# A change to a kernel

A Trainium2 kernel in raw Bass. Each change is traced through the code before it is run; then its result is given, and at the end why.

## The inputs

From the reference program:

~~~python
D_MODEL = 1024
BATCH = 1
SEQ = 512
DEPTH = 2
MEM_LEN = 256
GROUP_WIDTH = D_MODEL // 2
N_GROUPS = 4
MIX_WIDTH = N_GROUPS * GROUP_WIDTH
SWA_HEADS = 8
SWA_KV_HEADS = 2
SWA_HEAD_DIM = GROUP_WIDTH // SWA_HEADS
WINDOW = 128
REL_BUCKETS = 32
REL_MAX_DIST = 128
GDN_HEADS = 4
GDN_HEAD_DIM = GROUP_WIDTH // GDN_HEADS
GDN_CONV = 4
GDN_CHUNK = 64
MLA_HEADS = 4
MLA_NOPE_DIM = 128
MLA_ROPE_DIM = 64
MLA_V_DIM = GROUP_WIDTH // MLA_HEADS
MLA_Q_RANK = D_MODEL // 4
MLA_KV_RANK = D_MODEL // 8
ROPE_THETA = 10000.0
Q_BLOCK = 128
MEM_HEADS = 4
MEM_HEAD_DIM = GROUP_WIDTH // MEM_HEADS
RMS_EPS = 1e-6
NEG_INF = -1e30
IN_SPLITS = (
    SWA_HEADS * SWA_HEAD_DIM,
    SWA_KV_HEADS * SWA_HEAD_DIM,
    SWA_KV_HEADS * SWA_HEAD_DIM,
    GROUP_WIDTH,
    3 * GROUP_WIDTH,
    GDN_HEADS,
    GDN_HEADS,
    GROUP_WIDTH,
    MLA_Q_RANK,
    MLA_KV_RANK,
    MLA_ROPE_DIM,
    GROUP_WIDTH,
    MEM_HEADS * MEM_HEAD_DIM,
    GROUP_WIDTH,
)
D_IN = sum(IN_SPLITS)
~~~

The reference program's inputs, by name, type and shape:

~~~text
x: float32 [1, 512, 1024]
mem: float32 [1, 256, 1024]
positions: int32 [1, 512]
rel_bias: float32 [32, 8]
norm_pre: float32 [2, 1024]
norm_post: float32 [2, 1024]
w_in: float32 [2, 1024, 5320]
attn_sinks: float32 [2, 8]
gdn_conv_w: float32 [2, 4, 1536]
gdn_a_log: float32 [2, 4]
gdn_dt_bias: float32 [2, 4]
gdn_norm: float32 [2, 128]
mla_q_norm: float32 [2, 256]
mla_kv_norm: float32 [2, 128]
mla_w_uq: float32 [2, 256, 768]
mla_w_ukv: float32 [2, 128, 1024]
mem_norm: float32 [2, 1024]
mem_w_kv: float32 [2, 1024, 1024]
w_out: float32 [2, 2048, 1024]
~~~

## The kernel

This version passes the check below. Parts that the changes do not touch are left out, as marked.

~~~python
from contextlib import ExitStack
import itertools
import math
import numpy as np
import concourse.bass as bass
from concourse import mybir
F32 = mybir.dt.float32
F32R = mybir.dt.float32r
BF16 = mybir.dt.bfloat16
I32 = mybir.dt.int32
ALU = mybir.AluOpType
ACT = mybir.ActivationFunctionType
AX = mybir.AxisListType
P = 128
S, D, DEPTH, MEM = 512, 1024, 2, 256
T = S // P
KD = D // P
GW = D // 2
NH = 4
SWA_H, SWA_D = 8, 64
NOPE, ROPE = 128, 64
BUCKETS, MAX_DIST = 32, 128
CH = 64
# ... lines 24 to 27 left out
FB = 512
CONV = 4
OFF = {}
_at = 0
for _n, _w in (("a_q", 512), ("a_k", 128), ("a_v", 128), ("a_z", 512), ("b_q", 512), ("b_k", 512),
               ("b_v", 512), ("b_ab", 8), ("b_z", 512), ("c_q", 256), ("c_kv", 128), ("c_kr", 64),
               ("c_z", 512), ("d_q", 512), ("d_z", 512)):
    OFF[_n] = _at
    _at += _w
D_IN = _at
CONST_AT = {}
# ... lines 39 to 41 left out
    cols = []
# ... lines 43 to 59 left out
    half = BUCKETS // 2
# ... lines 61 to 65 left out
CONSTS = constants()
WC = KD * P
RAW_SLOTS, SPLIT_SLOTS = 4, 2
OUT_K = list(range(12, 16)) + list(range(4, 8)) + list(range(8, 12)) + list(range(0, 4))
MIX_SLOTS = 4
# ... lines 71 to 76 left out
GROUPS = [("D", h) for h in range(NH)] + [("C", h) for h in range(NH)] + [("A", blk) for blk in range(T)]
# ... lines 78 to 81 left out
LN_EXP = "natural_log_exp_and_others"
SCALE = {"D": float(P) ** -0.5, "C": float(NOPE + ROPE) ** -0.5, "A": 1.0}
def attention(units, fillers=()):
    steps, fillers = [], list(fillers)
    n = len(units)
    for i in range(n + 4):
# ... lines 88 to 95 left out
        if i >= 4:
            u = units[i - 4]
            if u == LAST_UNIT[GROUP_OF[u]]:
                steps.append(("pv", GROUP_OF[u]))
# ... lines 100 to 107 stand in the diff
STEPS += [("ab", 0), ("square", ("l2.", 0)), ("square", ("l2.", 1)), ("av", 0), ("ab_turn", 0), ("l2", 0),
          ("square", ("l2.", 2)), ("log_decay", 0), ("av_turn", 0), ("l2", 1), ("square", ("l2.", 3)),
          ("l2", 2), ("square", ("l2.", 4)), ("cum", 0), ("l2", 3)]
# ... lines 111 to 118 left out
for _n in range(S // CH):
    STEPS += [("state_v", _n)] + ([("gate", f"{'bc'[_n // 4]}_z.{_n % 4}")] if _n else []) + [("state_o", _n)]
STEPS += [("square", ("on", 0)), ("square", ("on", 1)), ("proj", "c_q.0"), ("delta_out", 0), ("square", ("on", 2)),
          ("proj", "c_q.1"), ("delta_out", 1), ("square", ("on", 3)), ("proj", "ckv"), ("delta_out", 2), ("square", ("c", 0)),
          ("proj", "ak"), ("delta_out", 3), ("square", ("c", 1)), ("rope", "k"), ("c_norm", 0), ("square", ("c", 2)),
          ("proj", "a_q.0"), ("c_norm", 1), ("proj", "a_q.1")]
# ... lines 125 to 135 stand in the diff
    for _c in {"proj": [_i], "gate": [_i], "mv": [f"mv.{_i}"], "av": ["av"], "ab": ["ab"], "out": [f"out.{_i}"],
               "rope": ["kr", "krs"] if _i == "k" else [],
# ... lines 138 to 143 stand in the diff
        "params": lambda: [("params", "A")],
        "xt": lambda: [(f"xt{i}.{kk}", "V") for kk in range(2)],
# ... lines 146 to 186 left out
    for kind, i in STEPS:
# ... lines 188 to 194 left out
        elif kind in ("l2", "qg", "delta_out", "c_norm"):
# ... lines 196 to 198 left out
TH_AT = {name: i for i, (name, _) in enumerate(TH)}
def sq_uses():
    uses = []
    for kind, i in STEPS:
# ... lines 203 to 207 left out
SQ_AT = {name: i for i, (name, _) in enumerate(SQ)}
N_PARAM_ROWS = KD + KD + 2 + 1 + 1 + 12 * CONV
PRE, MEMN, CQN, CKVN, GDNN, CONVW = 0, KD, 2 * KD, 2 * KD + 2, 2 * KD + 3, 2 * KD + 4
class Memory:
    def __init__(self, nc, ctx):
        def sb(name, shape, dt=F32):
            return ctx.enter_context(nc.sbuf_tensor(name, shape, dt))
        self.consts = sb("consts", [P, CONSTS.shape[1]])
        self.x = sb("x_rows", [P, T, D])
        self.h_hi = sb("h_hi", [P, KD, S], F32R)
        self.h_lo = sb("h_lo", [P, KD, S], F32R)
        self.w_raw = sb("w_raw", [P, RAW_SLOTS, WC])
        self.w_hi = sb("w_hi", [P, SPLIT_SLOTS, WC], F32R)
        self.w_lo = sb("w_lo", [P, SPLIT_SLOTS, WC], F32R)
        self.mix = sb("mix", [P, 16, S])
# ... lines 223 to 226 left out
        self.sq = sb("sq", [P, 2, S])
        self.prow = sb("param_rows", [N_PARAM_ROWS, P])
        self.pcol = sb("param_cols", [P, N_PARAM_ROWS])
# ... lines 230 to 235 stand in the diff
        n = int(np.prod(shape))
        v = self.arena[:, at:at + n]
        if len(shape) == 2:
            v = v.rearrange("p (a b) -> p a b", b=shape[1])
        elif len(shape) == 3:
            v = v.rearrange("p (a b c) -> p a b c", b=shape[1], c=shape[2])
        return v
    def const(self, name):
        at, n = CONST_AT[name]
# ... lines 245 to 255 stand in the diff
    SLAB = 64
    PER = 16
# ... lines 258 to 261 left out
    memT = m.mix[:, 8:12, :].rearrange("p k s -> p (k s)").rearrange("p (k c) -> p k c", k=KD)
    posi = hs[:, 0:512].bitcast(I32)
    posf = hs[:, 512:1024]
    wini = hs[:, 1024:1280].bitcast(I32)
    winf = hs[:, 1280:1536]
    ang, kk, red = hs[:, 1536:2048], hs[:, 2048:2560], hs[:, 2560:3072]
# ... lines 268 to 276 stand in the diff
        @block.sync
        def _(sp):
            sp.dma_start(m.consts[:, :], consts[:, :]).then_inc(s_const, 16)
            sp.dma_start(memr, mem[0].rearrange("(t p) d -> p t d", p=P)).then_inc(s_mem, 16)
# ... lines 281 to 302 stand in the diff
            n = 0
            for half in range(2):
                for g in range(1 - half, 4):
                    pool.wait_ge(s_free, first + last[(half, g)] + 1)
# ... lines 307 to 318 left out
        def _(act):
            act.wait_ge(s_mem, 16)
            for t in range(2):
                act.activation(junk, memr[:, t, :], ACT.Square, accum_out=ss[:, t:t + 1]).then_inc(s_stat, 1)
                act.wait_ge(s_stat, t + 1)
            act.wait_ge(s_const, 16)
            act.activation(lg, ss, ACT.Ln, scale=1.0 / D, bias=m.const("eps")).then_inc(s_stat, 1)
            act.wait_ge(s_stat, 3)
            act.activation(rs, lg, ACT.Exp, scale=-0.5).then_inc(s_mact, 1)
            act.wait_ge(s_trig, 1)
# ... lines 329 to 334 stand in the diff
            def link(ins):
                chain[0] += 1
                ins.then_inc(s_chain, 1)
                dve.wait_ge(s_chain, chain[0])
            dve.wait_ge(s_pos, 80)
# ... lines 340 to 350 left out
            def make_steps(sl):
# ... lines 352 to 354 left out
                lo = 32 if sl < 2 else 0
                for a in ((32, 64), (64, 128)) if lo else ((0, 128),):
                    ins = dve.scalar_tensor_tensor(
# ... lines 358 to 382 left out
            for t in range(2):
                dve.tensor_scalar(memr[:, t, :], memr[:, t, :], rs[:, t:t + 1], None, ALU.mult).then_inc(s_xs, 1)
            made = 1
            for i, task in enumerate(tasks):
                bank = m.ps[:, i % BANKS, :]
                if task[0] == "mem":
                    _, mt, kh = task
                    dve.wait_ge(s_fill, i + 1)
# ... lines 391 to 396 stand in the diff
                    made += 1
                dve.wait_ge(s_fill, i + 1)
                k0 = (sl % 2) * SLAB + part * PER
                dve.tensor_reduce(stage[:, 2 * g + sl // 2 - 1, :, k0:k0 + PER].rearrange("p h k -> p k h"),
                                  bank[:, 0:PER * 24].rearrange("p (k s h) -> p k h s", s=3, h=8),
                                  AX.X, ALU.add).then_inc(s_free, 1)
        @block.tensor
        def _(pe):
            pe.wait_ge(s_const, 16)
            for i, task in enumerate(tasks):
                bank = m.ps[:, i % BANKS, :]
                if i >= BANKS:
                    pe.wait_ge(s_free, i - BANKS + 1)
                if task[0] == "mem":
                    _, mt, kh = task
                    pe.wait_ge(s_xs, mt + 1)
                    for k in range(4):
                        last = pe.transpose(bank[:, k * P:(k + 1) * P], memr[:, mt, (4 * kh + k) * P:(4 * kh + k + 1) * P],
# ... lines 415 to 420 stand in the diff
                pe.wait_ge(s_steps, sl + 1)
                for k in range(PER):
                    last = pe.matmul(bank[:, 24 * k:24 * (k + 1)], steps[sl % 2][32 * g:32 * g + 32, part * PER + k, :],
# ... lines 424 to 438 stand in the diff
    dqT = m.view(9216, NH, S)
    ptD = m.view(11264, 2, 2, S)
# ... lines 441 to 460 left out
    uqr = m.mix[:, 3, :].rearrange("p (k b c) -> p k b c", k=2, b=2)
    ukv = m.arena[:, 13824:14848].rearrange("p (h c) -> p h c", h=NH)
# ... lines 463 to 474 stand in the diff
    gdiff, eg, ed, nbeg, vbs = (sm[:, 224 + 16 * i:240 + 16 * i] for i in range(5))
    gle = sm[:, 304:336].rearrange("p (t h c) -> p t h c", t=T, h=NH)
    ss2, lg2, rs2 = sm[:, 336:344], sm[:, 344:348], sm[:, 348:352]
    def th4(ap):
        return ap.rearrange("p (t h) -> p t h", t=T)
    def weights(name):
        return w[name][bass.ds(l, 1)]
    def done(name):
        who, n = freed(TASK_AT[name])
        return (s_act if who == "A" else s_dve), n
    def filled(name):
        return s_fill, TASK_AT[name] + 1
    def th_free(i):
        name, by = TH[i - 2]
        return done(name) if by == "bank" else used(name)
    def used(name):
        return s_thused, sum(by == "th" for _, by in TH[:TH_AT[name] + 1])
    def bank(name):
        return m.ps[:, TASK_AT[name] % BANKS, :]
# ... lines 494 to 498 left out
    def mix_ready(n):
# ... lines 500 to 502 left out
        return done({0: f"pv{len(GROUPS) - 1}", 2: f"pv{k - 4}", 3: f"pv{k - 12}"}[k // 4])
    def prob_of(u):
# ... lines 505 to 581 stand in the diff
                if kind == "solve_a":
                    lv, t = i
                    pool.wait_ge(*done(f"br{t}"))
                    if lv:
                        pool.wait_ge(*filled(f"p{(lv - 1, t)}"))
# ... lines 587 to 591 left out
        def _(pe):
            ident, ones = m.const("ident"), m.const("ones")
            def open_bank(name):
                i = TASK_AT[name]
                if i >= BANKS:
                    who, n = freed(i - BANKS)
                    pe.wait_ge(s_act if who == "A" else s_dve, n)
# ... lines 599 to 605 stand in the diff
                    pe.wait_ge(*before_lo)
                yield hi, other_lo
            def project(out, chunk, rhs_hi, rhs_lo, before_lo=None):
                n = 0
                for wt, rhs in passes(chunk, rhs_hi, rhs_lo, before_lo):
                    for k in range(KD):
                        last = pe.matmul(out, wt[:, k, :], rhs[:, k, :], start=(n == 0), stop=(n == 3 * KD - 1))
                        n += 1
                return last
# ... lines 615 to 621 stand in the diff
                    for kk in range(2):
                        b = open_bank(f"xt{i}.{kk}")
                        for k in range(4):
                            last = pe.transpose(b[:, k * P:(k + 1) * P], xs[:, i, (4 * kk + k) * P:(4 * kk + k + 1) * P], ident)
                        last.then_inc(s_fill, 1)
                elif kind in ("proj", "gate", "conv"):
# ... lines 628 to 635 stand in the diff
                elif kind == "mv":
                    if i == 0:
                        for mt in range(2):
# ... lines 639 to 645 stand in the diff
                            b = bank(f"mv{mt}")
                            pe.matmul(b, mem_hi[:, 2 * i + k, ms], hi[:, k, :], start=(i == 0 and k == 0), stop=False)
# ... lines 648 to 878 left out
                elif kind == "out":
                    if i == 0:
                        for t in range(T):
                            for n in range(2):
# ... lines 883 to 889 stand in the diff
                        for n in range(2):
                            b, c = bank(f"y{t}.{n}"), slice(n * FB, (n + 1) * FB)
# ... lines 892 to 899 left out
        def _(act):
            chain = [0]
            def link(ins):
                chain[0] += 1
                ins.then_inc(s_actc, 1)
                act.wait_ge(s_actc, chain[0])
            eps = m.const("eps")
            def tanh_half(src, name, first_wait):
                at = TH_AT[name]
# ... lines 909 to 927 left out
            def inv_root(task, name, scale):
                at = TH_AT[name]
# ... lines 930 to 934 left out
            def load_uq():
                act.dma_start(uq, weights("mla_w_uq").rearrange("a (k p) c -> p (a k) c", p=P)).then_inc(s_uq, 16)
                for k in range(2):
                    src = weights("mla_w_uq")[:, k * P:(k + 1) * P, :].rearrange("a p (h c) -> p (a h) c", h=NH)
                    swapped, plain = (x[:, k, :, :].rearrange("p b c -> p (b c)").rearrange("p (h c) -> p h c", h=NH) for x in (uqs, uqr))
                    for half in range(2):
                        c0 = NOPE + 32 * (1 - half)
                        act.dma_start(swapped[:, :, 32 * half:32 * half + 32], src[:, :, c0:c0 + 32]).then_inc(s_uq, 16)
                    act.dma_start(plain, src[:, :, NOPE:NOPE + ROPE]).then_inc(s_uq, 16)
                act.dma_start(ukv.rearrange("p h c -> p (h c)"), weights("mla_w_ukv").rearrange("a p c -> p (a c)")).then_inc(s_uq, 16)
            def load_bias(blk):
                lo = P if blk == 0 else 0
                act.dma_start(bias[:, blk % 2, :, lo:2 * P], bias_dram[blk, :, :, lo:2 * P]).then_inc(s_bias[blk % 2], 16)
            def copy(task, dst, src, scale=1.0):
                act.wait_ge(*filled(task))
# ... lines 950 to 972 stand in the diff
                    b = bank(f"proj {i}")
                    if group == "mk":
                        copy(f"proj {i}", mkT[:, j, :], b[:, 0:MEM])
                    else:
                        dst = {"d_q": dqT[:, j, :], "c_q": craw[:, min(j, 1), :], "ckv": craw[:, 2, :], "ak": akT,
# ... lines 978 to 1076 left out
                elif kind == "qg":
                    at = TH_AT[f"qg{i}"]
# ... lines 1079 to 1092 left out
                elif kind in ("qn", "kn", "cv"):
                    if (kind, i) == ("kn", 0):
                        act.wait_ge(s_mixB, NH)
                    dst = {"qn": qnT, "kn": knT, "cv": cvr}[kind][:, i, :]
# ... lines 1097 to 1122 stand in the diff
        def _(dve):
            chain = [0]
            def link(ins):
                chain[0] += 1
                ins.then_inc(s_dvec, 1)
                dve.wait_ge(s_dvec, chain[0])
            def th(name):
                at = TH_AT[name]
# ... lines 1131 to 1144 left out
            def l2_scale(j):
                t = th(f"l2{j}")
                dve.scalar_tensor_tensor(out=qkvT[:, j, :], in0=qkvT[:, j, :], scalar=0.5 * (float(P) ** -0.5 if j < 4 else 1.0),
                                         in1=t, op0=ALU.mult, op1=ALU.mult).then_inc(s_thused, 1)
            def delta_gate(h):
                t = th(f"delta_out{h}")
                dve.scalar_tensor_tensor(out=oT[:, h, :], in0=oT[:, h, :], scalar=col(GDNN), in1=t,
                                         op0=ALU.mult, op1=ALU.mult).then_inc(s_thused, 1)
                dve.wait_ge(*used(f"delta_out{h}"))
                dve.wait_ge(*done(f"gate b_z.{h}"))
# ... lines 1155 to 1171 stand in the diff
                                          over_free(m.pcol[:, PRE + 4 * kk:PRE + 4 * kk + 4]), ALU.mult).then_inc(s_dve, 1)
                elif kind == "h_split":
                    dve.wait_ge(*filled("mv1"))
                    for t in range(T):
                        tc = slice(t * P, (t + 1) * P)
                        dve.wait_ge(s_hhi, t + 1)
                        dve.tensor_tensor(m.h_lo[:, :, tc], hf[:, :, tc], m.h_hi[:, :, tc], ALU.subtract).then_inc(s_hlo, 1)
# ... lines 1179 to 1335 left out
                elif kind == "rope":
                    dst = krT if i == "k" else qrT[:, i, :]
# ... lines 1338 to 1340 left out
                    dve.tensor_tensor(prob_ca[:, 0, :], bank(f"ropes{i}"), m.sinT[:, :], ALU.mult).then_inc(s_dve, 1)
                    dve.wait_ge(*done(f"ropes{i}"))
                    dve.tensor_tensor(dst, dst, prob_ca[:, 0, :], ALU.add).then_inc(s_rope, 1)
                    dve.wait_ge(s_rope, ["k", 0, 1].index(i) + 1)
                elif kind == "mix_split":
                    dve.wait_ge(s_xhi, i + 1)
# ... lines 1347 to 1354 stand in the diff
                        for n in range(2):
                            c = slice(n * FB, (n + 1) * FB)
                            dve.scalar_tensor_tensor(out=ytmp[:, n, :], in0=bank(f"y{t}.{n}"), scalar=rs2[:, t:t + 1], in1=gpost[:, c],
                                                     op0=ALU.mult, op1=ALU.mult).then_inc(s_dve, 1)
                        for n in range(2):
# ... lines 1360 to 1374 stand in the diff
              "y_sum_ready", "y_rstd_ready"]
def program(nc, ins, out):
    with ExitStack() as ctx:
        m = Memory(nc, ctx)
        bias_dram = nc.dram_tensor("swa_bias", (T, P, SWA_H, 2 * P), F32, kind="Internal").ap()
        sems = [m._sem(n) for n in LAYER_SEMS]
        w = {n: ins[n] for n in ("norm_pre", "norm_post", "w_in", "attn_sinks", "gdn_conv_w", "gdn_a_log", "gdn_dt_bias",
# ... lines 1382 to 1388 stand in the diff
                @block.gpsimd
                def _(pool):
# ... lines 1391 to 1400 left out
def kernel(**inputs):
# ... lines 1402 to 1406 left out
    arrays, args = {}, {}
# ... lines 1408 to 1410 left out
        args[name] = nc.dram_tensor(f"in_{name}", a.shape, _mybir.dt.from_np(a.dtype), kind="ExternalInput").ap()
    arrays["in_consts"] = CONSTS
    args["consts"] = nc.dram_tensor("in_consts", CONSTS.shape, _mybir.dt.float32, kind="ExternalInput").ap()
# ... lines 1414 to 1417 left out
~~~

## The check

Each version is built for the chip and then run in the instruction-level simulator with its race detector on. The run must end, and the outputs must be finite and agree with the reference within bounds. A version can fail by a data race, a semaphore race, a deadlock, NaN or inf, wrong values, a read of memory that it has not written, or a refusal by the build. The simulator fills memory that was never written with NaN and refuses most reads of bytes that still belong to an earlier tile.

## Change 1, to the kernel above

~~~diff
--- before.py
+++ after.py
@@ -100,8 +100,7 @@
     return steps + fillers
 def mixed(*runs):
     return [x for row in itertools.zip_longest(*runs) for x in row if x is not None]
-STEPS = [("params", 0)]
-STEPS += mixed([("proj", f"mk.{h}") for h in range(NH)], [("xt", t) for t in range(T)])
+STEPS = mixed([("proj", f"mk.{h}") for h in range(NH)], [("xt", t) for t in range(T)])
 STEPS += [("mv", c) for c in range(NH)] + [("h_split", 0)]
 STEPS += [("proj", f"d_q.{h}") for h in range(NH)] + [("gate", f"d_z.{j}") for j in range(4)]
 STEPS += attention(range(0, 8), [("conv", j) for j in range(12)])
@@ -125,11 +124,12 @@
 STEPS += [("qn", h) for h in range(NH)] + [("kn", h) for h in range(NH)] + [("cv", t) for t in range(T)]
 STEPS += [("rope", 0), ("rope", 1)]
 STEPS += [("proj", f"a_q.{j}") for j in range(2, 4)] + [("gate", f"a_z.{j}") for j in range(4)]
+STEPS += [("params", 0)]
 STEPS += attention(range(8, 40))
 STEPS += [("mix_split", n) for n in range(MIX_SLOTS)]
 for _n in range(16):
-    STEPS += [("out", _n)] + ([("mix_split", _n + MIX_SLOTS)] if _n + MIX_SLOTS < 16 else [])
-STEPS += [("residual", 0)]
+    STEPS += [("out", _n)] + ([("mix_split", _n + MIX_SLOTS)] if _n + MIX_SLOTS < 16 else []) + ([("memory", 0)] if _n == 12 else [])
+STEPS += [("residual", t) for t in range(T + 2)]
 CHUNKS, CHUNK_USER = [], {}
 for _s in STEPS:
     _kind, _i = _s
@@ -138,6 +138,8 @@
                "conv": [f"b_{'qkv'[_i // 4 % 3]}.{_i % 4}"] if _kind == "conv" else []}.get(_kind, []):
         CHUNKS.append(_c)
         CHUNK_USER[_c] = _s
+CHUNK_USER["out.15"] = ("residual", 2)
+assert len(CHUNKS) % RAW_SLOTS == 0
 def tasks_of(step):
     kind, i = step
     return {
@@ -230,6 +232,10 @@
         self.stat = sb("stat", [P, 5, 2 * len(UNITS)])
         self.small = sb("small", [P, 352])
         self.arena = sb("arena", [P, 17920])
+        self.alog, self.dtb, self.sink = self.small[:, 12:16], self.small[:, 16:20], self.small[:, 20:28]
+        self.ss, self.lg, self.rstd = (self.small[:, 4 * i:4 * i + 4] for i in range(3))
+        self.mem_hi, self.mem_lo = (self.h_lo[:, 4 * i:4 * i + 4, :].rearrange("p k s -> p (k s)").rearrange(
+            "p (k c) -> p k c", k=KD) for i in range(2))
         self.ps = ctx.enter_context(nc.psum_tensor("ps", [P, BANKS, FB], F32))
         self._sem = lambda name: ctx.enter_context(nc.semaphore(name))
     def view(self, at, *shape):
@@ -245,11 +251,55 @@
         return self.consts[:, at:at + n]
 def heads(ap):
     return ap.rearrange("p (h c) -> p h c", h=NH)
-def prologue(nc, m, ctx, args, bias_dram, mem_dram):
+def pieces(w, l, name, slot):
+    def weights(src):
+        return w[src][bass.ds(l, 1)]
+    group, j = (name.split(".") + ["0"])[:2]
+    j = int(j)
+    n = 8 if name == "ab" else P
+    grid = slot[:, 0:KD * n].rearrange("p (k c) -> p k c", k=KD)
+    def cols(c0, n, at, src="w_in"):
+        return grid[:, :, at:at + n], weights(src)[:, :, c0:c0 + n].rearrange("a (k p) c -> p (a k) c", p=P)
+    if group == "mk":
+        return [cols(j * P, P, 0, "mem_w_kv")]
+    if group == "mv":
+        return [(slot.rearrange("p (k c) -> p k c", k=2),
+                 weights("mem_w_kv")[:, 2 * j * P:2 * (j + 1) * P, GW:2 * GW].rearrange("a (k p) c -> p (a k) c", p=P))]
+    if group == "ckv":
+        return [cols(OFF["c_kv"], P, 0)]
+    if group == "kr":
+        return [cols(OFF["c_kr"], ROPE, ROPE * i) for i in range(2)]
+    if group == "krs":
+        return [cols(OFF["c_kr"] + 32 * (1 - i % 2), 32, 32 * i) for i in range(4)]
+    if group in ("ak", "av", "ab"):
+        return [cols(OFF[{"ak": "a_k", "av": "a_v", "ab": "b_ab"}[group]], n, 0)]
+    if group in ("a_q", "a_z"):
+        return [cols(OFF[group] + 256 * half + 64 * j, 64, 64 * half) for half in range(2)]
+    if group == "out":
+        k = OUT_K[j]
+        if k < 4:
+            return [(slot[64 * half:64 * half + 64, :],
+                     weights("w_out")[:, 256 * half + 64 * k:256 * half + 64 * k + 64, :].rearrange("a p c -> (a p) c"))
+                    for half in range(2)]
+        return [(slot, weights("w_out")[:, k * P:(k + 1) * P, :].rearrange("a p c -> (a p) c"))]
+    return [cols(OFF[group] + j * P, P, 0)]
+def load_rows(eng, m, w, l, sem):
+    for name, at, n in (("norm_pre", PRE, KD), ("mem_norm", MEMN, KD), ("mla_q_norm", CQN, 2), ("mla_kv_norm", CKVN, 1),
+                        ("gdn_norm", GDNN, 1)):
+        eng.dma_start(m.prow[at:at + n, :], w[name][bass.ds(l, 1)].rearrange("a (k p) -> (a k) p", p=P)).then_inc(sem, 16)
+    eng.dma_start(m.prow[CONVW:CONVW + 12 * CONV, :],
+                  w["gdn_conv_w"][bass.ds(l, 1)].rearrange("a t (j p) -> (a t j) p", p=P)).then_inc(sem, 16)
+def load_scalars(eng, m, w, l, sem):
+    for dst, name in ((m.alog, "gdn_a_log"), (m.dtb, "gdn_dt_bias"), (m.sink, "attn_sinks")):
+        eng.dma_start(dst, w[name][bass.ds(l, 1)].partition_broadcast(P).rearrange("p a c -> p (a c)")).then_inc(sem, 16)
+def prologue(nc, m, w, ctx, args, bias_dram, mem_dram):
     x, mem, positions, rel_bias, consts = args
     sem = m._sem
     s_const, s_x, s_mem, s_pos, s_rb, s_bias_out = (sem(n) for n in (
         "const_in", "x_in", "mem_in", "pos_in", "rb_in", "bias_out"))
+    s_rows, s_scal, s_chunk, s_hi, s_rest, s_memhi = (sem(n) for n in (
+        "pro_rows_in", "pro_scalars_in", "pro_chunks_in", "pro_w_rounded", "pro_w_split", "pro_mem_rounded"))
+    s_pcol, s_gained = sem("pro_cols_ready"), sem("pro_mem_gained")
     s_chain, s_stat, s_mact, s_xs, s_steps, s_fill, s_free, s_trig, s_tab, s_sel, s_delta, s_zero, s_posf = (sem(n) for n in (
         "pro_chain", "mem_sums", "mem_rstd", "mem_scaled", "steps_ready", "pro_filled", "pro_freed",
         "angles_ready", "trig_ready", "masked", "delta_ready", "rb_zero", "posf_ready"))
@@ -268,9 +318,11 @@
     ang2 = hs[:, 3072:3584]
     rb, rbp, dl, r1, r2 = (hs[:, 3584 + 8 * i:3592 + 8 * i] for i in range(5))
     parts = hs[:, 3640:3652].bitcast(BF16)
-    junk = m.w_raw[:, 0, :]
-    ss, lg, rs = m.small[:, 0:2], m.small[:, 2:4], m.small[:, 4:6]
+    mem_gained = m.mix[:, 12:16, :].rearrange("p k s -> p (k s)").rearrange("p (k c) -> p k c", k=KD)
+    junk = m.sq[:, :, :].rearrange("p a s -> p (a s)")
+    ss, lg, rs = m.small[:, 32:34], m.small[:, 34:36], m.small[:, 36:38]
     tasks = [("mem", mt, kh) for mt in range(2) for kh in range(2)]
+    tasks += [("params",)]
     first = len(tasks)
     tasks += [("bias", sl, g, part) for sl in range(4) for g in range(1 if sl < 2 else 0, 4) for part in range(SLAB // PER)]
     with nc.Block() as block:
@@ -281,22 +333,30 @@
             sp.dma_start(posi, positions[0:1, :].partition_broadcast(P).rearrange("p a s -> p (a s)")).then_inc(s_pos, 16)
             for g in range(4):
                 lo = max(g - 1, 0) * P
-                w = P if g == 0 else 2 * P
-                sp.dma_start(wini[32 * g:32 * g + 32, 2 * P - w:2 * P],
-                             positions[0:1, lo:lo + w].partition_broadcast(32).rearrange("p a s -> p (a s)")).then_inc(s_pos, 16)
+                n = P if g == 0 else 2 * P
+                sp.dma_start(wini[32 * g:32 * g + 32, 2 * P - n:2 * P],
+                             positions[0:1, lo:lo + n].partition_broadcast(32).rearrange("p a s -> p (a s)")).then_inc(s_pos, 16)
             sp.wait_ge(s_zero, 2)
             for g in range(4):
                 sp.dma_start(rb[32 * g:32 * g + 32, :], rel_bias[:, :]).then_inc(s_rb, 16)
                 sp.dma_start(rbp[32 * g + 1:32 * g + 32, :], rel_bias[0:BUCKETS - 1, :]).then_inc(s_rb, 16)
+            load_rows(sp, m, w, 0, s_rows)
+            for i in range(RAW_SLOTS):
+                for dst, src in pieces(w, 0, CHUNKS[i], m.w_raw[:, i, :]):
+                    sp.dma_start(dst, src).then_inc(s_chunk, 16)
+            load_scalars(sp, m, w, 0, s_scal)
             sp.dma_start(m.x[:, :, :], x[0].rearrange("(t p) d -> p t d", p=P)).then_inc(s_x, 16)
-            sp.wait_ge(s_x, 16)
-            sp.wait_ge(s_free, first)
+            sp.wait_ge(s_free, first - 1)
             sp.dma_start(mem_dram[:, :, :], memT).then_inc(s_x, 16)
             sp.wait_ge(s_x, 32)
+            sp.wait_ge(s_scal, 3 * 16)
         @block.gpsimd
         def _(pool):
             pool.memset(rbp, 0.0).then_inc(s_zero, 1)
             pool.memset(m.pad[:, :, 0:CONV - 1], 0.0).then_inc(s_zero, 1)
+            for i in range(SPLIT_SLOTS):
+                pool.wait_ge(s_hi, i + 1)
+                pool.tensor_tensor(m.w_lo[:, i, :], m.w_raw[:, i, :], m.w_hi[:, i, :], ALU.subtract).then_inc(s_rest, 1)
             last = {}
             for i, (_, sl, g, part) in enumerate(tasks[first:]):
                 last[(sl // 2, g)] = i
@@ -329,6 +389,20 @@
             act.activation(m.cosT[:, :], ang2, ACT.Sin).then_inc(s_tab, 1)
             act.wait_ge(s_trig, 2)
             act.activation(m.sinT[:, :], ang, ACT.Sin).then_inc(s_tab, 1)
+            act.wait_ge(s_chunk, RAW_SLOTS * 16)
+            for i in range(SPLIT_SLOTS):
+                act.activation(m.w_hi[:, i, :], m.w_raw[:, i, :], ACT.Copy).then_inc(s_hi, 1)
+            act.wait_ge(s_x, 16)
+            for t in range(T):
+                act.activation(junk, m.x[:, t, :], ACT.Square, accum_out=m.ss[:, t:t + 1]).then_inc(s_stat, 1)
+                act.wait_ge(s_stat, 4 + t)
+            act.activation(m.lg, m.ss, ACT.Ln, scale=1.0 / D, bias=m.const("eps")).then_inc(s_stat, 1)
+            act.wait_ge(s_stat, 4 + T)
+            act.activation(m.rstd, m.lg, ACT.Exp, scale=-0.5).then_inc(s_stat, 1)
+            act.wait_ge(s_fill, first)
+            act.activation(m.pcol[:, :], m.ps[:, first - 1, 0:N_PARAM_ROWS], ACT.Copy).then_inc(s_pcol, 1)
+            act.wait_ge(s_gained, 1)
+            act.activation(m.mem_hi, mem_gained, ACT.Copy).then_inc(s_memhi, 1)
         @block.vector
         def _(dve):
             chain = [0]
@@ -391,6 +465,14 @@
                     dve.tensor_copy(memT[:, 4 * kh:4 * kh + 4, mt * P:(mt + 1) * P],
                                     bank.rearrange("p (k c) -> p k c", k=4)).then_inc(s_free, 1)
                     continue
+                if task[0] == "params":
+                    dve.wait_ge(s_pcol, 1)
+                    gain = m.pcol[:, MEMN:MEMN + KD].unsqueeze(2).to_broadcast([P, KD, MEM])
+                    dve.wait_ge(s_free, i)
+                    dve.tensor_tensor(mem_gained, memT, gain, ALU.mult).then_inc(s_gained, 1)
+                    dve.wait_ge(s_memhi, 1)
+                    dve.tensor_tensor(m.mem_lo, mem_gained, m.mem_hi, ALU.subtract).then_inc(s_free, 1)
+                    continue
                 _, sl, g, part = task
                 if made == sl + 1 and made < 4:
                     make_steps(made)
@@ -415,6 +497,11 @@
                                             m.const("ident"))
                     last.then_inc(s_fill, 1)
                     continue
+                if task[0] == "params":
+                    pe.wait_ge(s_rows, 6 * 16)
+                    pe.transpose(bank[:, 0:N_PARAM_ROWS], m.prow[:, :],
+                                 m.const("ident")[0:N_PARAM_ROWS, 0:N_PARAM_ROWS]).then_inc(s_fill, 1)
+                    continue
                 _, sl, g, part = task
                 if i == first:
                     pe.wait_ge(s_delta, 1)
@@ -424,15 +511,15 @@
                                      parts[32 * g:32 * g + 32, 0:24], start=True, stop=True)
                 last.then_inc(s_fill, 1)
 def layer(nc, m, l, w, bias_dram, mem_dram, layer_sems):
-    (s_fill, s_act, s_dve, s_slot, s_hi, s_split, s_part, s_par, s_mem, s_uq, s_bias, s_gpost, s_rstd, s_xs,
-     s_mhi, s_mlo, s_mfull, s_hhi, s_hlo, s_xhi, s_xlo, s_actc, s_dvec, s_neg, s_expA,
+    following = (l + 1) % DEPTH
+    (s_fill, s_act, s_dve, s_slot, s_hi, s_split, s_part, s_par, s_mem, s_uq, s_bias, s_gpost, s_scalars, s_xs,
+     s_mhi, s_mfull, s_hhi, s_hlo, s_xhi, s_xlo, s_actc, s_dvec, s_neg, s_expA,
      s_norm, s_taps, s_th, s_thused, s_sq, s_ab, s_nabs, s_ln1p, s_g, s_dec, s_diff, s_exps,
      s_bt, s_sol0, s_mixB, s_cq0, s_rope, s_xfin, s_ysum, s_yadd, s_y) = layer_sems
     xs = m.view(0, T, D)
     junk = m.arena[:, 4096:5120]
     memT = m.view(5120, KD, MEM)
-    mem_hi, mem_lo = (m.h_lo[:, 4 * i:4 * i + 4, :].rearrange("p k s -> p (k s)").rearrange("p (k c) -> p k c", k=KD)
-                      for i in range(2))
+    mem_hi, mem_lo = m.mem_hi, m.mem_lo
     hf = m.view(13824, KD, S)
     mkT = m.view(7168, NH, MEM)
     mvr = m.view(8192, 2, GW)
@@ -463,12 +550,11 @@
     aqT, akT = m.view(14848, NH, S), m.arena[:, 16896:17408]
     uq = m.mix[:, 0:3, :].rearrange("p k s -> p (k s)").rearrange("p (k c) -> p k c", k=2)
     bias = m.h_lo[:, :, :].rearrange("p k s -> p (k s)").bitcast(F32).rearrange("p (b h c) -> p b h c", b=2, h=8)
-    gpost = m.arena[:, 5120:6144]
-    ytmp = m.view(0, 2, S)
+    gpost = m.arena[:, 7168:8192]
+    ytmp = m.view(8192, 2, S)
     prob_d, prob_ca = m.view(13312, 2, S), m.pad[:, :, CONV - 1:CONV - 1 + S]
     sm = m.small
-    ss, lg, rstd = sm[:, 0:4], sm[:, 4:8], sm[:, 8:12]
-    alog, dtb, sink = sm[:, 12:16], sm[:, 16:20], sm[:, 20:28]
+    ss, lg, rstd, alog, dtb, sink = m.ss, m.lg, m.rstd, m.alog, m.dtb, m.sink
     abr = sm[:, 32:64].rearrange("p (t c) -> p t c", t=T)
     tb, beta, xdt, mx, nabs, lnp, g16, ea = (sm[:, 64 + 16 * i:80 + 16 * i] for i in range(8))
     gc = sm[:, 192:224]
@@ -505,77 +591,50 @@
         return (prob_d if UNITS[u][0] == "D" else prob_ca)[:, u % 2, :]
     def user_done(chunk):
         step = CHUNK_USER[chunk]
+        if chunk == "out.15":
+            return filled("y3.1")
         if step in PARTIAL:
             return s_part, PARTIAL.index(step) + 1
         name = {"kr": "ropek", "krs": "ropesk"}.get(chunk) or tasks_of(step)[-1][0]
         return filled(name)
-    def pieces(name, slot):
-        group, j = (name.split(".") + ["0"])[:2]
-        j = int(j)
-        n = 8 if name == "ab" else P
-        grid = slot[:, 0:KD * n].rearrange("p (k c) -> p k c", k=KD)
-        def cols(c0, n, at, src="w_in"):
-            return grid[:, :, at:at + n], weights(src)[:, :, c0:c0 + n].rearrange("a (k p) c -> p (a k) c", p=P)
-        if group == "mk":
-            return [cols(j * P, P, 0, "mem_w_kv")]
-        if group == "mv":
-            return [(slot.rearrange("p (k c) -> p k c", k=2),
-                     weights("mem_w_kv")[:, 2 * j * P:2 * (j + 1) * P, GW:2 * GW].rearrange("a (k p) c -> p (a k) c", p=P))]
-        if group == "ckv":
-            return [cols(OFF["c_kv"], P, 0)]
-        if group == "kr":
-            return [cols(OFF["c_kr"], ROPE, ROPE * i) for i in range(2)]
-        if group == "krs":
-            return [cols(OFF["c_kr"] + 32 * (1 - i % 2), 32, 32 * i) for i in range(4)]
-        if group in ("ak", "av", "ab"):
-            return [cols(OFF[{"ak": "a_k", "av": "a_v", "ab": "b_ab"}[group]], n, 0)]
-        if group in ("a_q", "a_z"):
-            return [cols(OFF[group] + 256 * half + 64 * j, 64, 64 * half) for half in range(2)]
-        if group == "out":
-            k = OUT_K[j]
-            if k < 4:
-                return [(slot[64 * half:64 * half + 64, :],
-                         weights("w_out")[:, 256 * half + 64 * k:256 * half + 64 * k + 64, :].rearrange("a p c -> (a p) c"))
-                        for half in range(2)]
-            return [(slot, weights("w_out")[:, k * P:(k + 1) * P, :].rearrange("a p c -> (a p) c"))]
-        return [cols(OFF[group] + j * P, P, 0)]
-    n_pieces = [len(pieces(c, m.w_raw[:, 0, :])) for c in CHUNKS]
-    def arrived(i):
-        return s_slot[i % RAW_SLOTS], 16 * sum(n_pieces[i % RAW_SLOTS:i + 1:RAW_SLOTS])
+    n_chunks = len(CHUNKS)
+    n_pieces = [len(pieces(w, 0, c, m.w_raw[:, 0, :])) for c in CHUNKS + CHUNKS[:RAW_SLOTS]]
+    def wait_arrived(eng, i):
+        if i >= RAW_SLOTS:
+            eng.wait_ge(s_slot[i % RAW_SLOTS], 16 * sum(n_pieces[i % RAW_SLOTS + RAW_SLOTS:i + 1:RAW_SLOTS]))
+    def wait_split(eng, i):
+        if i >= SPLIT_SLOTS:
+            eng.wait_ge(s_split, i - SPLIT_SLOTS + 1)
     def slots(i):
-        n = KD * 8 if CHUNKS[i] == "ab" else WC
+        n = KD * 8 if CHUNKS[i % n_chunks] == "ab" else WC
         return m.w_raw[:, i % RAW_SLOTS, 0:n], m.w_hi[:, i % SPLIT_SLOTS, 0:n], m.w_lo[:, i % SPLIT_SLOTS, 0:n]
     def chunks_behind(step):
-        return [i + SPLIT_SLOTS for i, c in enumerate(CHUNKS) if CHUNK_USER[c] == step and i + SPLIT_SLOTS < len(CHUNKS)]
+        return [i + SPLIT_SLOTS for i, c in enumerate(CHUNKS) if CHUNK_USER[c] == step]
     def w_parts(chunk):
         i, n = CHUNKS.index(chunk), 8 if chunk == "ab" else P
         return [x[:, i % SPLIT_SLOTS, 0:KD * n].rearrange("p (k c) -> p k c", k=KD) for x in (m.w_hi, m.w_lo)]
     with nc.Block() as block:
         @block.sync
         def _(sp):
-            r = m.prow
-            sp.dma_start(memT, mem_dram[:, :, :]).then_inc(s_mem, 16)
-            rows = [("norm_pre", PRE, KD), ("mem_norm", MEMN, KD), ("mla_q_norm", CQN, 2), ("mla_kv_norm", CKVN, 1),
-                    ("gdn_norm", GDNN, 1)]
-            for name, at, n in rows:
-                sp.dma_start(r[at:at + n, :], weights(name).rearrange("a (k p) -> (a k) p", p=P)).then_inc(s_par, 16)
-            sp.dma_start(r[CONVW:CONVW + 12 * CONV, :],
-                         weights("gdn_conv_w").rearrange("a t (j p) -> (a t j) p", p=P)).then_inc(s_par, 16)
-            for dst, name in ((alog, "gdn_a_log"), (dtb, "gdn_dt_bias"), (sink, "attn_sinks")):
-                sp.dma_start(dst, weights(name).partition_broadcast(P).rearrange("p a c -> p (a c)")).then_inc(s_par, 16)
-            for i, chunk in enumerate(CHUNKS):
-                if i >= RAW_SLOTS:
-                    sp.wait_ge(s_split, i - RAW_SLOTS + 1)
-                for dst, src in pieces(chunk, m.w_raw[:, i % RAW_SLOTS, :]):
+            for i in range(RAW_SLOTS, n_chunks + RAW_SLOTS):
+                wait_split(sp, i - RAW_SLOTS)
+                for dst, src in pieces(w, l if i < n_chunks else following, CHUNKS[i % n_chunks], m.w_raw[:, i % RAW_SLOTS, :]):
                     sp.dma_start(dst, src).then_inc(s_slot[i % RAW_SLOTS], 16)
+                if i == 2 * RAW_SLOTS:
+                    load_rows(sp, m, w, following, s_par)
+                if i == CHUNKS.index("out.7"):
+                    sp.wait_ge(*done(f"pv{len(GROUPS) - 1}"))
+                    sp.dma_start(memT, mem_dram[:, :, :]).then_inc(s_mem, 16)
+                    load_scalars(sp, m, w, following, s_scalars)
+            sp.wait_ge(s_scalars, 3 * 16)
+            for i in range(n_chunks, n_chunks + RAW_SLOTS):
+                wait_arrived(sp, i)
         @block.gpsimd
         def _(pool):
             def rest(i):
                 raw, hi, lo = slots(i)
-                pool.wait_ge(s_hi, i + 1)
+                pool.wait_ge(s_hi, i - SPLIT_SLOTS + 1)
                 pool.tensor_tensor(lo, raw, hi, ALU.subtract).then_inc(s_split, 1)
-            for i in range(SPLIT_SLOTS):
-                rest(i)
             for kind, i in STEPS:
                 for c in chunks_behind((kind, i)):
                     rest(c)
@@ -599,7 +658,7 @@
                 return bank(name)
             def passes(chunk, other_hi, other_lo, before_lo=None):
                 hi, lo = w_parts(chunk)
-                pe.wait_ge(s_split, CHUNKS.index(chunk) + 1)
+                wait_split(pe, CHUNKS.index(chunk))
                 yield hi, other_hi
                 yield lo, other_hi
                 if before_lo:
@@ -615,7 +674,7 @@
             for kind, i in STEPS:
                 if kind == "params":
                     b = open_bank("params")
-                    pe.wait_ge(s_par, 9 * 16)
+                    pe.wait_ge(s_par, 6 * 16)
                     pe.transpose(b[:, 0:N_PARAM_ROWS], m.prow[:, :], ident[0:N_PARAM_ROWS, 0:N_PARAM_ROWS]).then_inc(s_fill, 1)
                 elif kind == "xt":
                     pe.wait_ge(s_xs, i + 1)
@@ -628,8 +687,7 @@
                     chunk = f"b_{'qkv'[i // 4]}.{i % 4}" if kind == "conv" else i
                     b = open_bank(f"conv{i}" if kind == "conv" else f"{kind} {i}")
                     if chunk.startswith("mk"):
-                        pe.wait_ge(s_mhi, 1)
-                        project(b[:, 0:MEM], chunk, mem_hi, mem_lo, (s_mlo, 1)).then_inc(s_fill, 1)
+                        project(b[:, 0:MEM], chunk, mem_hi, mem_lo).then_inc(s_fill, 1)
                     else:
                         pe.wait_ge(s_hhi, T)
                         project(b, chunk, m.h_hi, m.h_lo, (s_hlo, T)).then_inc(s_fill, 1)
@@ -639,7 +697,7 @@
                             open_bank(f"mv{mt}")
                     at = CHUNKS.index(f"mv.{i}")
                     hi, lo = (x.rearrange("p (k c) -> p k c", k=2) for x in slots(at)[1:])
-                    pe.wait_ge(s_split, at + 1)
+                    wait_split(pe, at)
                     for mt in range(2):
                         ms = slice(mt * P, (mt + 1) * P)
                         for k in range(2):
@@ -883,7 +941,7 @@
                                 open_bank(f"y{t}.{n}")
                     x_hi, x_lo = (m.h_hi[:, 2 * (i % MIX_SLOTS) + j, :] for j in range(2))
                     w_hi, w_lo = m.w_hi[:, CHUNKS.index(f"out.{i}") % SPLIT_SLOTS, :], m.w_lo[:, CHUNKS.index(f"out.{i}") % SPLIT_SLOTS, :]
-                    pe.wait_ge(s_split, CHUNKS.index(f"out.{i}") + 1)
+                    wait_split(pe, CHUNKS.index(f"out.{i}"))
                     pe.wait_ge(s_xlo, i + 1)
                     for t in range(T):
                         rows = slice(t * P, (t + 1) * P)
@@ -950,23 +1008,16 @@
                 act.activation(dst, src, ACT.Copy, scale=scale).then_inc(s_act, 1)
             def round_chunk(i):
                 raw, hi, _ = slots(i)
-                act.wait_ge(*arrived(i))
-                if i >= SPLIT_SLOTS:
-                    act.wait_ge(*user_done(CHUNKS[i - SPLIT_SLOTS]))
+                wait_arrived(act, i)
+                act.wait_ge(*user_done(CHUNKS[i - SPLIT_SLOTS]))
                 act.activation(hi, raw, ACT.Copy).then_inc(s_hi, 1)
             for kind, i in STEPS:
                 if kind == "params":
-                    act.preload_act_table_set(LN_EXP)
+                    act.wait_ge(*used("c_norm1"))
                     copy("params", m.pcol[:, :], bank("params")[:, 0:N_PARAM_ROWS])
-                    for t in range(T):
-                        link(act.activation(junk, m.x[:, t, :], ACT.Square, accum_out=ss[:, t:t + 1]))
-                        if t == 1:
-                            act.wait_ge(s_mfull, 1)
-                            act.activation(mem_hi, memT, ACT.Copy).then_inc(s_mhi, 1)
-                    link(act.activation(lg, ss, ACT.Ln, scale=1.0 / D, bias=eps))
-                    act.activation(rstd, lg, ACT.Exp, scale=-0.5).then_inc(s_rstd, 1)
-                    for c in range(SPLIT_SLOTS):
-                        round_chunk(c)
+                elif kind == "memory":
+                    act.wait_ge(s_mfull, 1)
+                    act.activation(mem_hi, memT, ACT.Copy).then_inc(s_mhi, 1)
                 elif kind == "proj":
                     group, j = (i.split(".") + ["0"])[:2]
                     j = int(j)
@@ -1097,26 +1148,33 @@
                     copy(f"{kind}{i}", dst, bank(f"{kind}{i}"))
                 elif kind == "mix_split":
                     if i == 0:
+                        act.wait_ge(*filled(f"pv{len(GROUPS) - 1}"))
                         act.dma_start(gpost, weights("norm_post").partition_broadcast(P).rearrange("p a c -> p (a c)")).then_inc(s_gpost, 16)
                     act.wait_ge(*mix_ready(i))
                     if i >= MIX_SLOTS:
                         act.wait_ge(s_part, PARTIAL.index(("out", i - MIX_SLOTS)) + 1)
                     act.activation(m.h_hi[:, 2 * (i % MIX_SLOTS), :], m.mix[:, OUT_K[i], :], ACT.Copy).then_inc(s_xhi, 1)
                 elif kind == "residual":
-                    act.preload_act_table_set(LN_EXP)
-                    def root(t):
+                    if i == 0:
+                        act.preload_act_table_set(LN_EXP)
+                    if i < T:
+                        for n in range(2):
+                            act.wait_ge(*filled(f"y{i}.{n}"))
+                            act.activation(junk[:, 0:FB], bank(f"y{i}.{n}"), ACT.Square,
+                                           accum_out=ss2[:, 2 * i + n:2 * i + n + 1]).then_inc(s_ysum, 1)
+                            act.wait_ge(s_ysum, 2 * i + n + 1)
+                    t = i - 1
+                    if 0 <= t < T:
                         act.wait_ge(s_yadd, t + 1)
                         link(act.activation(rs2[:, t:t + 1], lg2[:, t:t + 1], ACT.Ln, scale=1.0 / D, bias=eps))
                         act.activation(rs2[:, t:t + 1], rs2[:, t:t + 1], ACT.Exp, scale=-0.5).then_inc(s_y, 1)
-                    for t in range(T):
-                        for n in range(2):
-                            act.wait_ge(*filled(f"y{t}.{n}"))
-                            act.activation(junk[:, 0:FB], bank(f"y{t}.{n}"), ACT.Square,
-                                           accum_out=ss2[:, 2 * t + n:2 * t + n + 1]).then_inc(s_ysum, 1)
-                            act.wait_ge(s_ysum, 2 * t + n + 1)
-                        if t:
-                            root(t - 1)
-                    root(T - 1)
+                    t = i - 2
+                    if 0 <= t < T:
+                        act.wait_ge(s_xfin, 2 * t + 2)
+                        link(act.activation(junk, m.x[:, t, :], ACT.Square, accum_out=ss[:, t:t + 1]))
+                    if i == T + 1:
+                        link(act.activation(lg, ss, ACT.Ln, scale=1.0 / D, bias=eps))
+                        link(act.activation(rstd, lg, ACT.Exp, scale=-0.5))
                 for c in chunks_behind((kind, i)):
                     round_chunk(c)
         @block.vector
@@ -1155,17 +1213,17 @@
                 dve.scalar_tensor_tensor(out=m.mix[:, 4 + h, :], in0=oT[:, h, :], scalar=0.5, in1=m.mix[:, 4 + h, :],
                                          op0=ALU.mult, op1=ALU.mult).then_inc(s_mixB, 1)
             for kind, i in STEPS:
-                if kind == "params":
+                if kind == "memory":
                     dve.wait_ge(*done("params"))
                     dve.wait_ge(s_mem, 16)
                     dve.tensor_tensor(memT, memT, over_free(m.pcol[:, MEMN:MEMN + KD], MEM), ALU.mult).then_inc(s_mfull, 1)
                     dve.wait_ge(s_mfull, 1)
                     dve.wait_ge(s_mhi, 1)
-                    dve.tensor_tensor(mem_lo, memT, mem_hi, ALU.subtract).then_inc(s_mlo, 1)
-                    dve.wait_ge(s_rstd, 1)
-                    for t in range(T):
-                        dve.tensor_scalar(xs[:, t, :], m.x[:, t, :], rstd[:, t:t + 1], None, ALU.mult).then_inc(s_xs, 1)
+                    link(dve.tensor_tensor(mem_lo, memT, mem_hi, ALU.subtract))
                 elif kind == "xt":
+                    if i == 0:
+                        for t in range(T):
+                            dve.tensor_scalar(xs[:, t, :], m.x[:, t, :], rstd[:, t:t + 1], None, ALU.mult).then_inc(s_xs, 1)
                     for kk in range(2):
                         dve.wait_ge(*filled(f"xt{i}.{kk}"))
                         dve.tensor_tensor(hf[:, 4 * kk:4 * kk + 4, i * P:(i + 1) * P], heads(bank(f"xt{i}.{kk}")),
@@ -1347,8 +1405,13 @@
                     slot = 2 * (i % MIX_SLOTS)
                     dve.tensor_tensor(m.h_hi[:, slot + 1, :], m.mix[:, OUT_K[i], :], m.h_hi[:, slot, :], ALU.subtract).then_inc(s_xlo, 1)
                 elif kind == "residual":
-                    dve.wait_ge(s_gpost, 16)
-                    def add(t):
+                    if i == 0:
+                        dve.wait_ge(s_gpost, 16)
+                    if i < T:
+                        dve.wait_ge(s_ysum, 2 * i + 2)
+                        dve.tensor_tensor(lg2[:, i:i + 1], ss2[:, 2 * i:2 * i + 1], ss2[:, 2 * i + 1:2 * i + 2], ALU.add).then_inc(s_yadd, 1)
+                    t = i - 1
+                    if 0 <= t < T:
                         dve.wait_ge(s_y, t + 1)
                         if t:
                             dve.wait_ge(s_xfin, 2 * t)
@@ -1360,15 +1423,9 @@
                             c = slice(n * FB, (n + 1) * FB)
                             dve.wait_ge(*done(f"y{t}.{n}"))
                             dve.tensor_tensor(m.x[:, t, c], m.x[:, t, c], ytmp[:, n, :], ALU.add).then_inc(s_xfin, 1)
-                    for t in range(T):
-                        dve.wait_ge(s_ysum, 2 * t + 2)
-                        dve.tensor_tensor(lg2[:, t:t + 1], ss2[:, 2 * t:2 * t + 1], ss2[:, 2 * t + 1:2 * t + 2], ALU.add).then_inc(s_yadd, 1)
-                        if t:
-                            add(t - 1)
-                    add(T - 1)
 LAYER_SEMS = ["bank_filled", "freed_by_act", "freed_by_dve", "chunk_in0", "chunk_in1", "chunk_in2", "chunk_in3", "w_rounded", "w_split",
-              "part_done", "params_in", "memory_in", "uq_in", "bias_in0", "bias_in1", "gpost_in", "rstd_ready", "xs_ready",
-              "mem_hi_ready", "mem_lo_ready", "mem_gained", "h_hi_ready", "h_lo_ready", "mix_hi_ready", "mix_lo_ready",
+              "part_done", "params_in", "memory_in", "uq_in", "bias_in0", "bias_in1", "gpost_in", "scalars_in", "xs_ready",
+              "mem_hi_ready", "mem_gained", "h_hi_ready", "h_lo_ready", "mix_hi_ready", "mix_lo_ready",
               "act_chain", "dve_chain", "neg_max_ready", "exp_ready", "prob_ready", "taps_done", "th_ready", "th_used",
               "squares_ready", "ab_ready", "nabs_ready", "ln1p_ready", "log_decay_ready", "decay_ready", "diff_ready", "exps_ready",
               "level_ready", "solve0_ready", "mix_delta_ready", "cq0_ready", "rope_ready", "x_ready", "y_sums_ready",
@@ -1382,7 +1439,7 @@
                                  "gdn_norm", "mla_q_norm", "mla_kv_norm", "mla_w_uq", "mla_w_ukv", "mem_norm", "mem_w_kv", "w_out")}
         grouped = sems[0:3] + [sems[3:7]] + sems[7:13] + [sems[13:15]] + sems[15:]
         mem_dram = nc.dram_tensor("mem_normed", (P, KD, MEM), F32, kind="Internal").ap()
-        prologue(nc, m, ctx, (ins["x"], ins["mem"], ins["positions"], ins["rel_bias"], ins["consts"]), bias_dram, mem_dram)
+        prologue(nc, m, w, ctx, (ins["x"], ins["mem"], ins["positions"], ins["rel_bias"], ins["consts"]), bias_dram, mem_dram)
         with nc.Fori(0, DEPTH) as l:
             layer(nc, m, l, w, bias_dram, mem_dram, grouped)
             with nc.Block() as block:
~~~

### Trace

1. The diff in order:
   - Step list: `("params", 0)` moves before `attention(range(8, 40))`, `("memory", 0)` follows `out.12`, and residual becomes T+2 = 6 steps. `CHUNK_USER["out.15"]` becomes `("residual", 2)`.
   - `Memory`: names for `small[0:28]`, and for `mem_hi`/`mem_lo` in `h_lo`.
   - `pieces`, `load_rows` and `load_scalars` become shared functions.
   - Prologue tiles: `junk` moves to `m.sq`, statistics to `small[32:38]`, `mem_gained` is `mix[12:16]`, and a `("params",)` task makes `first` 5.
   - Prologue sync: loads of rows, four chunks and scalars are added; the `s_x` wait before the `mem_dram` store goes; `s_free` is compared with `first - 1`.
   - Prologue Pool, Act, DVE, PE: splits of two chunks, x statistics, parameter columns, memory split.
   - Layer: `gpost` at arena 7168, `ytmp` at 8192, chunk indices begin at 4 (raw) or 2 (split) and run into the following layer, `s_par` 96, new `s_scalars`, `s_rstd` and `s_mlo` dropped, `memory` and `residual` rewritten.

2. Chunks in the prologue. The first four chunks are mk.0 to mk.3, one piece each, so `s_chunk` ends at 64 and `act.wait_ge(s_chunk, RAW_SLOTS * 16)` needs all four. Act rounds slots 0 and 1 (`s_hi` 1, 2) and Pool subtracts after each. The prologue's old junk was `w_raw[:, 0, :]`; it is now `m.sq` with 2 x 512 = 1024 columns, equal to D. The loaded slot is not overwritten by printed code.

3. Chunks in the layer. Raw i=4 has `wait_split(sp, 0)`, no wait, since slot 0 was split before the block. i=6 needs `s_split` 1 (chunk 2), and i=7 needs 2. Middle: i=8 needs 3, so chunk 4 was consumed and arrived before slot 0 receives again. Last: i=n+3 needs chunk n-1 split, `s_split` n-2. Splits total n: indices 2 to n+1. `out.14` gives index n, and the override makes `out.15` give n+1, behind `y3.1`. n is a multiple of 4, so slot parity holds across the iteration. `wait_arrived` sums pieces from i%4+4, which omits the preloaded one. The counts agree.

4. Params task in the prologue. Index 4, bank 4. PE waits `s_rows` 6*16 = 96, the six DMAs of `load_rows`. Act waits `s_fill` 5, reads the bank and raises `s_pcol`. DVE waits `s_pcol` 1 and `s_free` 4, writes `mem_gained`, raises `s_gained`, waits `s_memhi`, then raises `s_free` to 5. The bank's next user (index 12 if BANKS is 8) waits 5, so the Act read is ordered. Is there a cycle? Act reaches that point after trig, chunks and x, none of which need DVE's params branch. No cycle in printed lines.

5. Prologue memory. `mem_hi` and `mem_lo` occupy `h_lo`. `hs` holds positions and bias tables, 3652 columns, and its definition is left out (lines 258 to 261). It cannot be placed from what is printed. `mem_gained` at `mix[12:16]` is clear of `memT` at `mix[8:12]`.

6. `s_x`. Does the removed wait matter? Sync now issues:
   `sp.dma_start(m.x[:, :, :], ...).then_inc(s_x, 16)`
   `sp.wait_ge(s_free, first - 1)`
   `sp.dma_start(mem_dram[:, :, :], memT).then_inc(s_x, 16)`
   Act has the new `act.wait_ge(s_x, 16)` followed by Square over `m.x[:, t, :]`. What orders the store after the x load has landed? `s_free` reaches 4 from DVE's four memory copies. Those depend on the memory transposes, which depend on `s_xs`, the memory statistics and `s_const`. None waits on `s_x`. The old line `sp.wait_ge(s_x, 16)` stood between the two DMAs and is gone.

7. By hand: x is 2 MiB, issued after the rows, chunks and scalars. DVE may reach `s_free` 4 while x is still in flight. The store is then issued with both DMAs adding to `s_x`. The Trainium skill's DMA page states that each engine posts its own +1, that completion is not FIFO per issuing engine, and that two DMAs in flight on one semaphore can satisfy a wait before the first has landed. So Act's wait for 16 can be met by, for example, 6 counts from x and 10 from the store, or 16 from the store alone. Act would then read `m.x` rows not yet written.

8. Does anything else hold it? Act's earlier waits are `s_trig`, `s_chunk` and `s_stat`; none covers x. `s_chunk` 64 comes from earlier DMAs, not from the x load. Conversely the store does not wait for Act: its `s_free` 4 needs neither `s_pcol` nor the x statistics. `sp.wait_ge(s_x, 32)` needs the full sum of both and is sound, but it is Sync's and stands later. The suspicion stays open: two unordered increments can meet one wait.

9. Scalar loads use `s_scal` 48, the total of three, at the end. In the layer `s_par` 96 and `s_scalars` 48 are full totals. `s_mem` has one DMA. These do not share the fault.

10. Parameter columns reused. `params` in the layer overwrites `m.pcol` after `used("c_norm1")`; DVE uses before it are in queue order and that wait covers them. Readers of `m.pcol` are partly left out. Its rows were reloaded at i=8 while the previous transpose was in the earlier block, so `prow` is free.

11. `memory`. SP loads `memT` (arena 5120 to 7168) after the last pv is evacuated. DVE waits `s_mem` and `done("params")`, Act rounds after `s_mfull`, DVE subtracts after `s_mhi`. `mem_hi` lies in `h_lo`, whose bias users ended with attention; mix parts use `h_hi`. `gpost` 7168 to 8192 waits for the last pv, and it lies over `mkT`, whose readers were earlier matmuls. `ytmp` 8192 to 9216 is over `mvr`, also finished.

12. `residual`. i=0: Act raises `s_ysum` to 2, DVE adds and raises `s_yadd` 1. i=1: Act roots tile 0, DVE adds `x_ready` up to 2. i=2: Act waits `s_xfin` 2 and squares x tile 0. i=5: Act waits `s_xfin` 8, then makes `rstd`. DVE's step i=4 gives 7 and 8, and needs `s_y` 4 from Act's step 4. No cycle. The next layer's `xs` reads `rstd` after the block ends.

13. Forecast. Layer pipelining holds in its counts. The remaining fault is in the prologue: Act's `s_x` 16 against two concurrent DMA increments with no order between them. It is structural rather than a matter of chance timing, since no chain of waits separates them, and a race detector would be expected to name the semaphore before any stale value of x shows. The unseen placement of `hs` is a lesser doubt.

Verdict before the run: it fails with a semaphore race (chance of passing: 8 in 100).

### Result

The version failed with a semaphore race.

~~~text
SemaphoreRace: SP (I-83) increments semaphore 150:x_in from 16 to 32 and is not ordered after Activation (I-156)'s wait for it >= 16, which can be met by SP (I-81) (incremented it to 16) and also by this update: on hardware the wait may pass after either.
~~~

## Trying a fix

Steps 6 to 8 found it: SP (I-81) is the load of `m.x`, SP (I-83) the `mem_dram` store, Activation (I-156) `act.wait_ge(s_x, 16)`. The store's increment must follow the load's completion; restoring the removed wait supplies that order without another semaphore.

~~~diff
--- before.py
+++ after.py
@@ -347,4 +347,5 @@
             load_scalars(sp, m, w, 0, s_scal)
             sp.dma_start(m.x[:, :, :], x[0].rearrange("(t p) d -> p t d", p=P)).then_inc(s_x, 16)
+            sp.wait_ge(s_x, 16)
             sp.wait_ge(s_free, first - 1)
             sp.dma_start(mem_dram[:, :, :], memT).then_inc(s_x, 16)
~~~

The store is issued only after SP has seen all 16 counts of the load, so its increment cannot help to meet Activation's wait, and `sp.wait_ge(s_x, 32)` stays exact. The load depends on nothing behind the new wait, so no cycle arises. The remaining risk is a fault hidden by the first: the placement of `hs` against `mem_hi` and `mem_lo`, or the layer's reused tiles. Chance of passing: 82 in 100.

The patched version passed the check.

The run confirms that the added wait removes the race and that no further fault shows; the patched version was not run on a chip. The cause's "must follow the load's completion" is too strong: being ordered after Activation's wait, or giving the store its own semaphore, would also do. The patch cures the fault but gives back the change's removed wait, and so the store's possible overlap with the x load.

## Why change 1 failed

For a wait for at least a count, an increment that it did not count is safe when ordered after the wait, or after the increments that it counted. The message applies this rule. In the earlier kernel the printed waits on `s_x` were Sync's own: one before the store and one for the full sum after it.

A chip could be harmed too. The Trainium skill's DMA page says that engines post their +1s separately and that two DMAs in flight on one semaphore can pass a wait before the first has landed. Activation could then square stale rows of x and spoil `m.rstd`. This was not run on a chip.

The trace in hindsight. The forecast was right, decided by steps 6 and 7. Step 8 is false in "Act's earlier waits are `s_trig`, `s_chunk` and `s_stat`". The printed code also has `act.wait_ge(s_mem, 16)` and `act.wait_ge(s_const, 16)`, neither of which covers x, so its conclusion stands. The recounted figures hold: `first` 5, 96 for rows, 48 for scalars, `s_split` n-2 for the last load. Steps 5 and 10 rested partly on left-out lines, the placement of `hs` and the readers of `m.pcol`. The patched version keeps both arrangements, which settles those doubts for the simulator only.

To carry over. When a change adds a wait on a semaphore, or removes an order that stood between its increments, list every increment of that semaphore and check that each one that a wait does not count is ordered after that wait or after the increments that it counts. A DMA that a wait does not count, issued without either order, needs one of the two orders added, or its own semaphore, or the wait raised to the full sum.
